# A change to a kernel

A Trainium2 kernel in Tile. Each change is traced through the code before it is run; then its result is given, and at the end why.

## The inputs

From the reference program:

~~~python
D_MODEL = 1024
BATCH = 1
SEQ = 512
DEPTH = 1
CHUNK = 64
QBLK = 128
A_QBLK = CHUNK
HEAD_DIM = 64
A_HEADS = 8
A_DIM = A_HEADS * HEAD_DIM
IDX_HEADS = 8
IDX_DIM = 64
TOPK_MAX = 256
B_HEADS = 8
B_DIM = B_HEADS * HEAD_DIM
C_HEADS = 4
C_HEAD_DIM = 128
C_DIM = C_HEADS * C_HEAD_DIM
N_MEM = 256
N_BRANCH = 3
D_FF = ((8 * D_MODEL // 3 + 255) // 256) * 256
REL_BUCKETS = 32
REL_MAX_DIST = 128
EPS = 1e-6
SPLIT_SIZES = (A_DIM, A_DIM, A_DIM, IDX_HEADS * IDX_DIM, IDX_DIM, IDX_HEADS,
               B_DIM, B_DIM, B_DIM, C_DIM, N_BRANCH * D_MODEL)
N_IN = sum(SPLIT_SIZES)
DEPTH_2 = 2
N_A = DEPTH_2 // 2
N_B = DEPTH_2 - N_A
PLE_DIM = 256
ROPE_THETA = 10000.0
A_HEADS_2 = 4
A_DQK = 128
A_DV = 256
A_QK = A_HEADS_2 * A_DQK
A_VW = A_HEADS_2 * A_DV
A_CONV = 4
A_CHUNK = 64
A_COLS = 2 * A_QK + 3 * A_VW + 2 * A_HEADS_2
B_KV_HEADS = 4
B_HD = 128
DILATED_GROUPS = ((128, 1), (512, 4), (2048, 16))
B_GROUPS = len(DILATED_GROUPS)
B_QW = B_GROUPS * B_KV_HEADS * B_HD
def setup_inputs(seed=0):
    out = dict(first_inputs(seed))
    for name, value in second_inputs(seed + 1).items():
        if name != "x":
            out[name + "_2"] = value
    return out
def setup_inputs(seed=0):
    import zlib
    import numpy as np
    out = dict(_drawn_inputs(seed))
    spreads = {}
    factors = {'b_gate': 8.0,
     'g_mem': 8.0,
     'g_mix_post': 3.319,
     'g_ffn_pre': 3.147,
     'g_ffn_post': 4.719,
     'hnorm_a_2': 3.598,
     'norm_kv_2': 8.0,
     'knorm_2': 8.0,
     'norm_b_2': 8.0,
     'qnorm_b_2': 8.0,
     'ple_norm_2': 7.307}
    for name, (base, spread) in spreads.items():
        noise = np.random.default_rng([zlib.crc32(name.encode()), seed]).standard_normal(out[name].shape)
        drawn = base * np.exp(spread * noise) if base else spread * noise
        out[name] = __import__('jax').numpy.asarray(drawn.astype(out[name].dtype))
    for name, factor in factors.items():
        out[name] = (out[name] * factor).astype(out[name].dtype)
    return out
~~~

## The kernel

This version passes the check below. Parts that the changes do not touch are left out, as marked.

~~~python
import math
from contextlib import ExitStack
import numpy as np
import concourse.bass as bass
import concourse.tile as tile
from concourse import mybir
from concourse import bass_isa
F32 = mybir.dt.float32
F32R = mybir.dt.float32r
BF = mybir.dt.bfloat16
AF = mybir.ActivationFunctionType
OP = mybir.AluOpType
PSUM = bass.MemoryType.PSUM
RMAX = bass_isa.ReduceOp.max
T = 512
# ... lines 16 to 63 left out
class K:
# ... lines 65 to 74 left out
    def mark(s, name):
        pass
# ... lines 77 to 91 left out
    def mm(s, out, l, r, start=False, stop=False):
        s.nc.tensor.matmul(out, l, r, start=start, stop=stop, skip_group_check=True)
    def mm3(s, out, l, r, start=False, stop=False):
        s.mm(out, l[0], r[0], start=start)
        s.mm(out, l[0], r[1])
        s.mm(out, l[1], r[0], stop=stop)
# ... lines 98 to 123 left out
    def w(s, *spec):
        if spec not in s.ready:
            s.pre(*spec)
        return s.ready.pop(spec)
    def blk(s, u, b, m=128):
        return (u[0][:, b * m:(b + 1) * m], u[1][:, b * m:(b + 1) * m])
    def fm_g(s, spec, xs, evac, n=T, m=128):
        u = s.w(*spec)
        ps = s.dps.tile([128, T], F32, name="dps")
        for k in range(8):
            s.mm3(ps[:m, :n], s.blk(u, k, m), (xs[0][:, k, :n], xs[1][:, k, :n]), k == 0, k == 7)
            if k == 3:
                yield
        evac(ps)
        yield
    def fm(s, *args, **kw):
        for _ in s.fm_g(*args, **kw):
            pass
    def fm4_g(s, wname, c0s, xs, evac, nk=8, mid=None, banks=None):
        with ExitStack() as c:
            if banks:
                pt = banks()
                pss = [pt[:, T * i:T * i + T] for i in range(4)]
            else:
                pp = s.pool("fm4", 4, PSUM, ctx=c)
                pss = [pp.tile([128, T], F32, name="fm4") for _ in range(4)]
            g = mid() if mid else iter(())
            for kk in range(nk // 2):
                u = s.w("fm4", wname, tuple(c0s), kk)
                for k2 in range(2):
                    k = 2 * kk + k2
                    for m in range(4):
                        s.mm3(pss[m], s.blk(u, 4 * k2 + m), (xs[0][:, k], xs[1][:, k]), k == 0, k == nk - 1)
                    if k >= 3:
                        next(g, None)
                    yield
            s.drain(g)
            for m in range(4):
                evac(m, pss[m])
# ... lines 163 to 165 left out
    def with_mid(g, mid):
        h = mid()
        for n, _ in enumerate(g):
            if n >= 3:
                next(h, None)
            yield
    @staticmethod
    def weave(main, fill):
        for n in main:
            for _ in range(n):
                next(fill, None)
    @staticmethod
    def drain(g):
        for _ in g:
# ... lines 180 to 192 left out
    def ssq(s, src, n=T):
        nc = s.nc
        with ExitStack() as c:
# ... lines 196 to 204 left out
            S = s.tmp.tile([128, T], F32, name="t512")[:, :n]
# ... lines 206 to 209 left out
    def rstd_g(s, S, n, D, bcp=None, cols=True):
        nc = s.nc
        nt = n // 128
        ps = s.aps.tile([128, T], F32, name="aps")
        bc = (bcp or s.bcp).tile([128, T], F32, name="bc")
        if not cols:
            s.mm(ps[:, :n], s.cst("ones"), S, True, True)
            s.act(bc[:, :n], ps[:, :n], AF.Ln, scale=1.0 / D, bias=s.epsc)
            s.act(bc[:, :n], bc[:, :n], AF.Exp, scale=-0.5)
            yield
            return bc, None
        for t in range(nt):
            s.mm(ps[:, t:t + 1], S[:, 128 * t:128 * t + 128], s.cst("ones")[:, 0:1], True, True)
# ... lines 223 to 231 left out
        nc.vector.tensor_copy(bc[:, :n], ps2[:, :n])
        return bc, cl
    def rstd_from(s, *args, **kw):
        g = s.rstd_g(*args, **kw)
        try:
            while True:
                next(g)
# ... lines 239 to 254 left out
    def setup(s):
# ... lines 256 to 265 left out
        s.bcp = s.pool("bc", 2)
        s.dps = s.pool("dps", 3, PSUM)
# ... lines 268 to 270 left out
        s.xs = (xsp.tile([128, 8, T], F32R, name="xh"), xsp.tile([128, 8, T], F32R, name="xl"))
        s.h = hp.tile([128, 8, T], F32, name="h")
        s.vecs = s.const.tile([128, NV], F32, name="vecs")
        s.csts = s.const.tile([128, NCST], F32, name="csts")
        s.mhalf = s.const.tile([128, 4], F32, name="mhalf")
        nc.gpsimd.memset(s.mhalf, -0.5)
        s.epsc = s.const.tile([128, 1], F32, name="epsc")
        nc.gpsimd.memset(s.epsc, EPS)
        s.identb = s.const.tile([128, 128], BF, name="identb")
        s.sticknegb = s.const.tile([128, 128], BF, name="sticknegb")
        s.chunknegb = s.const.tile([128, 128], BF, name="chunknegb")
    def mixers(s):
        nc, A = s.nc, s.A
        with ExitStack() as ph:
            s.gp = s.pool("gates", 1, ctx=ph)
            s.yp = s.pool("y", 1, ctx=ph)
            s.y32 = s.pool("y32", 2, ctx=ph)
            nc.sync.dma_start(s.vecs, A["vec"])
            x = s.h
            iq = [1536 + 128 * m for m in range(4)]
            nc.sync.dma_start(x[:, 0, :], A["x"][:, 0, :])
            s.pre("fm4", "w_in", tuple(iq), 0)
            for k in range(1, 8):
                nc.sync.dma_start(x[:, k, :], A["x"][:, k, :])
            nc.sync.dma_start(s.csts, A["cst"])
            nc.vector.tensor_copy(s.identb, s.cst("ident"))
            nc.vector.tensor_copy(s.sticknegb, s.cst("stickneg"))
            nc.vector.tensor_copy(s.chunknegb, s.cst("chunkneg"))
            s.xsplit(x, "g_mix_pre")
            s.merged = s.h
            with ExitStack() as ia:
                s.idxp = s.pool("idx", 1, ctx=ia)
                s.dsa_mem(x, iq)
                with ExitStack() as br:
                    s.stick_branch(br)
                s.dsa_topk()
                with ExitStack() as br:
                    s.dsa_branch(br)
            if s.dbg: s.dbg("merged", s.merged)
            s.mark("wout")
            for k in range(8):
                s.split(s.xs[0][:, k], s.xs[1][:, k], s.merged[:, k])
            for k in range(8):
                nc.sync.dma_start(s.h[:, k, :], A["x"][:, k, :])
            r = s.gp.tile([128, 8, T], F32, name="G")
            S = [None]
            s.fm4("w_out", [128 * m for m in range(4)], s.xs, lambda m, ps: s.post_ev(r, S, m, ps))
            for m in range(4, 8):
                s.fm(("fm", "w_out", 128 * m, 128), s.xs, lambda ps: s.post_ev(r, S, m, ps))
            s.ple_proj(0, lambda: s.post_norm(r, S, "g_mix_post"))
        if s.dbg: s.dbg("x1", s.h)
    def post_ev(s, r, S, m, ps, prev=None):
        nc = s.nc
        if prev is None:
            nc.scalar.activation(r[:, m], ps, AF.Copy)
        else:
            nc.vector.tensor_tensor(r[:, m], ps, prev, op=OP.add)
        if S[0] is None:
            S[0] = s.bcp.tile([128, T], F32, name="bc")
            nc.scalar.activation(S[0], r[:, m], AF.Square)
        else:
            t = s.tmp.tile([128, T], F32, name="t512")
            nc.scalar.activation(t, r[:, m], AF.Square)
            nc.vector.tensor_tensor(S[0], S[0], t, op=OP.add)
    def post_norm(s, r, S, g):
        nc = s.nc
        s.mark("postnorm")
        bc, _ = s.rstd_from(S[0], T, 1024, cols=False)
        for k in range(8):
            t = s.tmp.tile([128, T], F32, name="t512")
            nc.vector.scalar_tensor_tensor(t, r[:, k], s.vec(g, k), bc, op0=OP.mult, op1=OP.mult)
            nc.gpsimd.tensor_tensor(s.h[:, k], s.h[:, k], t, op=OP.add)
    def gates_g(s, b, G):
        nc = s.nc
        for m in range(8):
            yield from s.fm_g(("fm", "w_in", 4168 + 1024 * b + 128 * m, 128), s.xs,
                              lambda ps: nc.vector.tensor_tensor(G[:, m], ps, s.bc, op=OP.mult))
    def gates_sigmoid(s, b, G):
        s.table(SIGM)
        for m in range(8):
            s.act(G[:, m], G[:, m], AF.Sigmoid, bias=s.vec("b_gate", 8 * b + m))
        s.table(EXPLN)
# ... lines 353 to 365 stand in the diff
                    t = s.tmp.tile([128, T], F32, name="t512")
                    nc.vector.tensor_tensor(t, ps, G[:, m], op=OP.mult)
                    nc.gpsimd.tensor_tensor(s.merged[:, m], s.merged[:, m], t, op=OP.add)
    def ynew(s):
        return (s.yp.tile([128, 4, T], F32R, name="yh"), s.yp.tile([128, 4, T], F32R, name="yl"))
    def tokmajor_g(s, xs, wspecs, evac, ntt=4):
        with ExitStack() as c:
            pp = s.pool("vps", ntt, PSUM, ctx=c)
            pss = [pp.tile([128, T], F32, name="vps") for _ in range(ntt)]
            for kk in range(4):
                u = s.w(*wspecs, kk)
                for k2 in range(2):
                    k = 2 * kk + k2
                    w = (u[0][:, 512 * k2:512 * k2 + 512], u[1][:, 512 * k2:512 * k2 + 512])
                    for t in range(ntt):
                        x = (xs[0][:, k, 128 * t:128 * t + 128], xs[1][:, k, 128 * t:128 * t + 128])
                        s.mm3(pss[t], x, w, k == 0, k == 7)
                    yield
            for t in range(ntt):
                evac(t, pss[t])
    def stack(s, S, src):
        nc = s.nc
        for hh in range(2):
            r, o = slice(64 * hh, 64 * hh + 64), slice(64 - 64 * hh, 128 - 64 * hh)
            nc.scalar.activation(S[hh][r], src[r], AF.Copy)
            nc.vector.tensor_tensor(S[hh][o], src[r], S[hh][r].bitcast(F32), op=OP.subtract)
    def dup(s, DH, DL, src):
        nc = s.nc
        for hh in range(2):
            r, o = slice(64 * hh, 64 * hh + 64), slice(64 - 64 * hh, 128 - 64 * hh)
            nc.scalar.activation(DH[r, hh], src[r], AF.Copy)
            nc.vector.tensor_copy(DH[o, hh], DH[r, hh].bitcast(F32))
            nc.vector.tensor_tensor(DL[r, hh], src[r], DH[r, hh].bitcast(F32), op=OP.subtract)
            nc.vector.tensor_copy(DL[o, hh], DL[r, hh].bitcast(F32))
    def dsa_mem(s, x, iqc):
        nc, A = s.nc, s.A
        ip = s.idxp
        s.mark("index")
        s.pool_share = 0.5
        s.score = [None] + [ip.tile([128, 128 * (t + 1)], F32, name="score%d" % t) for t in (1, 2, 3)]
        s.maskb = [s.chunknegb] + [ip.tile([128, 128 * (t + 1)], BF, name="mask%d" % t) for t in (1, 2, 3)]
        with ExitStack() as br:
            mp = s.pool("mem", 1, ctx=br)
            mkT = mp.tile([128, 4, 256], F32, name="mkT")
            mv = mp.tile([128, 2, T], F32, name="mv")
            cq = mp.tile([128, 4, T], F32, name="cq")
            mstat = {}
            with ExitStack() as c:
                wk = s.pool("iw", 2, ctx=c)
                one = s.pool("iw1", 1, ctx=c)
                iqs = [one.tile([128, T], F32R, name="iqs%d" % h) for h in range(8)]
                def ev(m, ps):
                    q = wk.tile([128, T], F32, name="q")
                    nc.vector.tensor_tensor(q, ps, s.bc, op=OP.mult)
                    s.stack(iqs[2 * m:2 * m + 2], q)
                def mid():
                    s.bc, s.cols = yield from s.rstd_g(S, T, 1024)
                S = s.ssq(x)
                s.fm4("w_in", iqc, s.xs, ev, mid=mid)
                ikh = one.tile([128, T], F32R, name="ikh")
                ikl = one.tile([128, T], F32R, name="ikl")
                iw = one.tile([128, 32], F32, name="iw")
                iwT = one.tile([8, T], F32, name="iwT")
                def ev(ps):
                    k32 = wk.tile([128, T], F32, name="q")
                    nc.vector.tensor_tensor(k32[0:64], ps[0:64], s.bc[0:64], op=OP.mult)
                    nc.vector.tensor_tensor(k32[64:128], ps[0:64], s.bc[0:64], op=OP.mult)
                    s.split(ikh, ikl, k32)
                    nc.vector.scalar_tensor_tensor(iwT, ps[64:72], 8 ** -0.5, s.bc[64:72], op0=OP.mult, op1=OP.mult)
                s.fm(("fm", "w_in", 2048, 72), s.xs, ev, m=72)
                mh, ml = s.ynew()
                mh = mh.rearrange("p a (b n) -> p (a b) n", b=2)
                ml = ml.rearrange("p a (b n) -> p (a b) n", b=2)
                mem = s.gp.tile([128, 8, T], F32, name="G")[:, :, :256]
# ... lines 440 to 445 stand in the diff
                        nc.scalar.activation(mv[:, t], ps, AF.Copy, scale=mstat["c"][:, t:t + 1])
                    def mid():
                        mstat["b"], mstat["c"] = yield from s.rstd_g(Sm, 256, 1024, bcp=mp)
                    yield from s.with_mid(s.tokmajor_g((mh, ml), ("tm", "w_mem_kv", 512), ev, 2), mid)
                    for h in range(4):
# ... lines 451 to 459 stand in the diff
                        nc.tensor.transpose(pt[:, 8 * t:8 * t + 8], iwT[:, 128 * t:128 * t + 128],
                                            s.cst("ident")[0:8, 0:8])
                    nc.vector.tensor_copy(iw, pt[:, :32])
                    for h in range(8):
                        for t in (3, 2, 1):
                            n = 128 * (t + 1)
                            sp = sps.tile([128, T], F32, name="sps")
                            l = iqs[h][:, 128 * t:128 * t + 128]
                            s.mm(sp[:, :n], l, ikh[:, :n], start=True)
                            s.mm(sp[:, :n], l, ikl[:, :n], stop=True)
                            r = wk.tile([128, T], F32, name="r")
                            nc.scalar.activation(r[:, :n], sp[:, :n], AF.Relu, scale=0.125)
                            w = iw[:, 8 * t + h:8 * t + h + 1]
                            if h == 0:
                                nc.vector.tensor_scalar(s.score[t], r[:, :n], w, None, op0=OP.mult)
# ... lines 475 to 481 stand in the diff
                next(fill)
                s.weave(score_g(), fill)
                s.drain(fill)
                if s.dbg: s.dbg("score3", s.score[3])
            s.mark("mem")
            yh, yl = s.ynew()
            G = s.gp.tile([128, 8, T], F32, name="G")
            with ExitStack() as c:
                wk = s.pool("memw", 2, ctx=c)
                zps = s.pool("zps", 2, PSUM, ctx=c)
                ops = s.pool("ops", 2, PSUM, ctx=c)
                sc = 128 ** -0.5
                st = {}
                def logits(h):
                    z = wk.tile([128, 2, T], F32, name="z")
                    for m in range(2):
                        zp = zps.tile([128, T], F32, name="zps")
                        s.mm(zp, mkT[:, h, 128 * m:128 * m + 128], cq[:, h], True, True)
                        nc.scalar.activation(z[:, m], zp, AF.Copy)
                    mx = wk.tile([128, T], F32, name="mx")
                    nc.vector.tensor_tensor(mx, z[:, 0], z[:, 1], op=OP.max)
                    mb = wk.tile([128, T], F32, name="mb")
                    nc.gpsimd.partition_all_reduce(mb, mx, 128, RMAX)
                    for m in range(2):
                        nc.vector.tensor_tensor(z[:, m], z[:, m], mb, op=OP.subtract)
                    s.act(z, z, AF.Exp, scale=sc)
                    es = wk.tile([128, T], F32, name="es")
                    nc.gpsimd.tensor_tensor(es, z[:, 0], z[:, 1], op=OP.add)
                    st[h] = z, es
                def values(h):
                    e, es = st.pop(h)
                    op = ops.tile([128, T], F32, name="ops")
                    for m in range(2):
                        s.mm(op, mv[:, m, 128 * h:128 * h + 128], e[:, m], m == 0, m == 1)
                    dp = ops.tile([128, T], F32, name="ops")
                    s.mm(dp, s.cst("ones"), es, True, True)
                    rd = s.tmp.tile([128, T], F32, name="t512")
                    s.act(rd, dp, AF.Ln)
                    s.act(rd, rd, AF.Exp, scale=-1.0)
                    y = s.y32.tile([128, T], F32, name="y32")
                    nc.vector.tensor_tensor(y, op, rd, op=OP.mult)
                    if s.dbg: s.dbg("attC%d" % h, y)
                    s.split(yh[:, h], yl[:, h], y)
# ... lines 525 to 536 stand in the diff
    def dsa_topk(s):
        nc = s.nc
        for t in (1, 2, 3):
            n = 128 * (t + 1)
            w = s.score[t]
            nc.gpsimd.memset(w[0:64, n - 64:n], LOWEST)
            for it in range(16):
                m8 = s.small.tile([128, 8], F32, name="m8")
                nc.vector.max(m8, w)
                nc.vector.match_replace(w, m8, w, SENT)
            nc.vector.tensor_scalar(s.maskb[t], w, SENT, NEG, op0=OP.not_equal, op1=OP.mult)
    def stick_branch(s, br):
        nc = s.nc
        s.mark("stick")
        s.pool_share, s.hi_dve = 0.5, True
        vp = s.pool("bv", 1, ctx=br)
        v = vp.tile([128, 4, T], F32, name="v")
        keep = vp.tile([128, 1280], BF, name="keep")
        nc.gpsimd.memset(keep, 1.0)
        for c in (0, 256, 384, 768):
            nc.gpsimd.memset(keep[:, c:c + 1], 0.0)
# ... lines 558 to 572 stand in the diff
            KH = pr.tile([128, 2, T], F32R, name="KH")
            KL = pr.tile([128, 2, T], F32R, name="KL")
            pairs[j] = QS, KH, KL
            def evq(ps):
                q = s.tmp.tile([128, T], F32, name="t512")
                nc.vector.scalar_tensor_tensor(q, ps, 0.125, s.bc, op0=OP.mult, op1=OP.mult)
                s.stack(QS, q)
            def evk(ps):
                k = s.tmp.tile([128, T], F32, name="t512")
                nc.vector.tensor_tensor(k, ps, s.bc, op=OP.mult)
                s.dup(KH, KL, k)
            yield from s.fm_g(("fm", "w_in", 2120 + 128 * j, 128), s.xs, evq)
            yield from s.fm_g(("fm", "w_in", 2632 + 128 * j, 128), s.xs, evk)
        def logits(h):
            j, hh = divmod(h, 2)
            QS, KH, KL = pairs[j]
            zt = zpp.tile([128, 3 * T], F32, name="z")
            z = zt[:, :1280]
            for t in (3, 2, 0, 1):
                n = 128 * (t + 1)
                o = zt[:, QOFF[t]:QOFF[t] + n]
                q = QS[hh][:, 128 * t:128 * t + 128]
                s.mm(o, q, KH[:, hh, :n], start=t != 0)
                s.mm(o, q, KL[:, hh, :n])
                s.mm(o[:, n - 128:], s.sticknegb, s.identb, stop=True)
            e = wk.tile([128, 1280], F32, name="e")
            nc.scalar.activation(e, z, AF.Abs)
            s.act(e, e, AF.Exp, scale=-1.0)
            s.act(e, e, AF.Ln, bias=1.0)
            nc.vector.scalar_tensor_tensor(e, z, 0.0, e, op0=OP.max, op1=OP.add)
            c = wk.tile([128, 1280], F32, name="c")
            nc.vector.tensor_tensor_scan(c[:, ::-1], keep, e[:, ::-1], 0.0, op0=OP.mult, op1=OP.add)
            nc.vector.tensor_tensor(c, z, c, op=OP.subtract)
            s.act(c, c, AF.Exp)
            st[h] = c
        def transp(h):
            a = st[h]
            aT = w1.tile([128, 1280], F32, name="aT")
            for lo, n, ii, pool in ((0, 512, (0,), s.aps), (512, 512, (1, 3), s.dps), (1024, 256, (2,), s.dps)):
                ps = pool.tile([128, T], F32, name=("aps" if pool is s.aps else "dps"))
                for i in ii:
                    for t in range(i, 4):
                        c = TOFF[i] - lo + 128 * (t - i)
                        nc.tensor.transpose(ps[:, c:c + 128], a[:, QOFF[t] + 128 * i:QOFF[t] + 128 * i + 128],
                                            s.cst("ident"))
                nc.scalar.activation(aT[:, lo:lo + n], ps[:, :n], AF.Copy)
            st[h] = aT
        def values(h):
            j, hh = divmod(h, 2)
            a = st.pop(h)
            o = ops.tile([128, T], F32, name="o")
            for i in range(4):
                s.mm(o[:, 128 * i:], v[:, i, 128 * j:128 * j + 128], a[:, TOFF[i]:TOFF[i] + TW[i]], i == 0, i == 3)
            if hh == 0:
                ys[j] = s.y32.tile([128, T], F32, name="y32")
            r = slice(64 * hh, 64 * hh + 64)
            nc.scalar.activation(ys[j][r], o[r], AF.Copy)
            if hh:
                if s.dbg: s.dbg("attB%d" % j, ys[j])
                s.split(yh[:, j], yl[:, j], ys[j])
        def main():
            for h in range(8):
                logits(h)
                yield 2
                if h:
                    transp(h - 1)
# ... lines 639 to 646 stand in the diff
        def fill():
            g = s.gates_g(1, G)
            for j in range(1, 4):
                yield from proj(j)
                for _ in range(4):
# ... lines 652 to 660 stand in the diff
    def dsa_branch(s, br):
        nc, A = s.nc, s.A
        s.mark("dsa")
        s.pool_share, s.hi_dve = 0.5, False
        vp = s.pool("av", 1, ctx=br)
        v = vp.tile([128, 4, 4, 192], F32, name="v")
        nc.gpsimd.memset(v[:, :, :, 64:128], 1.0)
        def ev(t, ps):
            p4 = ps.rearrange("p (a b c) -> p a b c", a=4, b=2)
            for b in range(2):
                nc.scalar.activation(v[:, t, :, 128 * b:128 * b + 64], p4[:, :, b, :], AF.Copy,
# ... lines 672 to 686 stand in the diff
            QH = pr.tile([128, 2, T], F32R, name="QH")
            QL = pr.tile([128, 2, T], F32R, name="QL")
            pairs[j] = KS, QH, QL
            def evq(ps):
                q = s.tmp.tile([128, T], F32, name="t512")
                nc.vector.tensor_tensor(q, ps, s.bc, op=OP.mult)
                s.dup(QH, QL, q)
            def evk(ps):
                k = s.tmp.tile([128, T], F32, name="t512")
                nc.vector.tensor_tensor(k, ps, s.bc, op=OP.mult)
                s.stack(KS, k)
            yield from s.fm_g(("fm", "w_in", 128 * j, 128), s.xs, evq)
            yield from s.fm_g(("fm", "w_in", 512 + 128 * j, 128), s.xs, evk)
        def logits(h):
            j, hh = divmod(h, 2)
            KS, QH, QL = pairs[j]
            strip = wk.tile([128, T], F32, name="strip")
            nc.sync.dma_start(strip, A["relb"][h])
            zt = zpp.tile([128, 3 * T], F32, name="z")
            for i in (0, 1, 3, 2):
                zi = zt[:, TOFF[i]:TOFF[i] + TW[i]]
                k = KS[hh][:, 128 * i:128 * i + 128]
                s.mm(zi, k, QH[:, hh, 128 * i:], start=i != 3)
                s.mm(zi, k, QL[:, hh, 128 * i:])
                for t in range(i, 4):
                    s.mm(zi[:, 128 * (t - i):128 * (t - i) + 128],
                         s.maskb[t][:, 128 * i:128 * i + 128] if t else s.chunknegb, s.identb, stop=t == 3)
            l = wk.tile([128, 1280], F32, name="l")
            for i in range(4):
                sl = slice(TOFF[i], TOFF[i] + TW[i])
                nc.vector.scalar_tensor_tensor(l[:, sl], zt[:, sl], 0.125, strip[:, :TW[i]],
                                               op0=OP.mult, op1=OP.add)
            mx = w1.tile([128, T], F32, name="mx")
            nc.vector.tensor_copy(mx[:, :128], l[:, :128])
            nc.vector.tensor_tensor(mx[:, 128:], l[:, 128:512], l[:, 512:896], op=OP.max)
            nc.vector.tensor_tensor(mx[:, 256:], mx[:, 256:], l[:, 1024:1280], op=OP.max)
            nc.vector.tensor_tensor(mx[:, 384:], mx[:, 384:], l[:, 896:1024], op=OP.max)
            mb = wk.tile([128, T], F32, name="mb")
            nc.gpsimd.partition_all_reduce(mb, mx, 128, RMAX)
            for i in range(4):
                sl = slice(TOFF[i], TOFF[i] + TW[i])
                nc.vector.tensor_tensor(l[:, sl], l[:, sl], mb[:, 128 * i:], op=OP.subtract)
            s.act(l, l, AF.Exp)
            st[h] = l
        def values(h):
            j, hh = divmod(h, 2)
            a = st.pop(h)
            o = ops.tile([128, T], F32, name="o")
            for i in range(4):
                s.mm(o[:, 128 * i:], v[:, i, j, 64 * hh:64 * hh + 128], a[:, TOFF[i]:TOFF[i] + TW[i]],
                     i == 0, i == 3)
            if hh == 0:
                ys[j] = s.y32.tile([128, T], F32, name="y32")
            r, d = slice(64 * hh, 64 * hh + 64), slice(64 - 64 * hh, 128 - 64 * hh)
            rd = s.tmp.tile([128, T], F32, name="t512")
            s.act(rd[r], o[d], AF.Ln)
            s.act(rd[r], rd[r], AF.Exp, scale=-1.0)
            nc.vector.tensor_tensor(ys[j][r], o[r], rd[r], op=OP.mult)
            if hh:
                if s.dbg: s.dbg("attA%d" % j, ys[j])
                s.split(yh[:, j], yl[:, j], ys[j])
        def main():
            for h in range(8):
                logits(h)
                yield 3
                if h:
                    values(h - 1)
            yield 4
            values(7)
        def fill():
            g = s.gates_g(0, G)
            for j in range(1, 4):
                yield from proj(j)
                for _ in range(2):
# ... lines 761 to 768 stand in the diff
        s.up("w_up_a", yh, yl, G, False)
        s.pool_share = 0.0
    def ffn(s):
        nc = s.nc
        s.mark("ffn")
        xs = s.xs
        with ExitStack() as ph:
            fp = s.pool("f", 1, ctx=ph)
            rp = s.pool("fr", 1, ctx=ph)
            wk = s.pool("fw", 2, ctx=ph)
            s.xsplit(s.h, "g_ffn_pre")
            st = {}
            def mid():
                S = s.ssq(s.h)
                yield
                st["bc"] = (yield from s.rstd_g(S, T, 1024, cols=False))[0]
                s.table(SILU)
            r = rp.tile([128, 8, T], F32, name="r")
            S = [None]
            def gate(pg):
                g = wk.tile([128, T], F32, name="g")
                nc.vector.tensor_tensor(g, pg, st["bc"], op=OP.mult)
                s.act(g, g, AF.Silu)
                nc.gpsimd.tensor_tensor(g, g, st["bc"], op=OP.mult)
                return g
            for half in range(2):
                fh = fp.tile([128, 11, T], F32R, name="fh")
                fl = fp.tile([128, 11, T], F32R, name="fl")
                def act(i, g, pu):
                    f = wk.tile([128, T], F32, name="f")
                    nc.vector.tensor_tensor(f, pu, g, op=OP.mult)
                    s.split(fh[:, i], fl[:, i], f)
                i0 = 0
                gs = {}
                if half == 0:
                    def ev(m, ps):
                        if m < 2:
                            gs[m] = gate(ps)
                        else:
                            act(m - 2, gs[m - 2], ps)
                    s.fm4("w_ffn_in", [0, 128, 2816, 2944], xs, ev, mid=mid)
                    i0 = 2
                for i in range(i0, 11):
                    m = 11 * half + i
                    def evg(ps):
                        gs[i] = gate(ps)
                    s.fm(("fm", "w_ffn_in", 128 * m, 128), xs, evg)
                    s.fm(("fm", "w_ffn_in", 2816 + 128 * m, 128), xs, lambda ps: act(i, gs[i], ps))
                u = None
                for m in range(8):
                    ps = s.dps.tile([128, T], F32, name="dps")
                    for k in range(11):
                        b = 11 * m + k
                        if b % 8 == 0:
                            u = s.w("ffo", half, b // 8)
                        s.mm3(ps, s.blk(u, b % 8), (fh[:, k], fl[:, k]), k == 0, k == 10)
                    if half == 0:
                        nc.scalar.activation(r[:, m], ps, AF.Copy)
                    else:
                        s.post_ev(r, S, m, ps, r[:, m])
            s.table(EXPLN)
            s.ple_proj(1, lambda: s.post_norm(r, S, "g_ffn_post"))
        if s.dbg: s.dbg("x2", s.h)
    def mlstm(s):
        nc, A = s.nc, s.A
        s.mark("mlstm")
        xs = s.xs
        S = s.ssq(s.h)
        with ExitStack() as ph:
            qp = s.pool("mq", 1, ctx=ph)
            s.xsplit(s.h, "norm_a")
            st = {}
            def mid():
                st["bc"], st["cols"] = yield from s.rstd_g(S, T, 1024)
            qk = qp.tile([128, 8, T], F32, name="qk")
            v = qp.tile([128, 4, 1024], F32, name="v")
            nM = qp.tile([4, T], F32, name="M4")
            en = qp.tile([4, T], F32, name="en4")
            uc = qp.tile([128, 16], F32, name="uc")
            with ExitStack() as c3:
                cp = s.pool("cb", 2, ctx=c3)
                cb = [cp.tile([128, T + 4], F32, name="cb") for _ in range(2)]
                for i in range(2):
                    nc.gpsimd.memset(cb[i][:, 0:4], 0.0)
                def conv(m, ps):
                    c = cb[m % 2]
                    nc.vector.tensor_tensor(c[:, 4:], ps, st["bc"], op=OP.mult)
# ... lines 856 to 861 left out
                bc, cols = st["bc"], st["cols"]
                gp = s.pool("mg", 1, ctx=c3)
                ig, fg, e, one4, b, u = [gp.tile([4, T], F32, name="g%d" % i) for i in range(6)]
                def ev(ps):
                    nc.vector.tensor_tensor(ig, ps[0:4], bc[0:4], op=OP.mult)
                    nc.vector.tensor_scalar(ig, ig, s.vec("b_i")[0:4], None, op0=OP.add)
                    nc.vector.tensor_tensor(fg, ps[32:36], bc[32:36], op=OP.mult)
# ... lines 869 to 880 left out
                s.fm(("mg",), xs, ev, m=64)
                for m in range(4, 8):
                    s.fm(("fm2", "w_in_a_2", 128 * m, 128), xs, lambda ps: conv(m, ps))
# ... lines 884 to 896 left out
            for m in range(8):
                s.fm(("fm2", "w_in_a_2", 2048 + 128 * m, 128), xs,
                     lambda ps: nc.vector.tensor_tensor(o[:, m], ps, bc, op=OP.mult))
# ... lines 900 to 903 left out
            with ExitStack() as c2:
# ... lines 905 to 923 left out
                def weights(h):
                    E, Mb = hs[h]
                    zt = zpp.tile([128, 4 * T], F32, name="z")
                    for i in (0, 1, 3, 2):
                        s.mm(zt[:, TOFF[i]:TOFF[i] + TW[i]], qk[:, 4 + h, 128 * i:128 * i + 128], qk[:, h, 128 * i:],
# ... lines 929 to 936 left out
                def values(h):
                    E = hs[h][0]
                    for d in range(2):
                        nm = s.dps.tile([128, T], F32, name="dps")
                        for i in range(4):
                            s.mm(nm[:, 128 * i:], v[:, i, 256 * h + 128 * d:256 * h + 128 * d + 128],
                                 E[:, TOFF[i]:TOFF[i] + TW[i]], i == 0, i == 3)
                        nc.vector.tensor_tensor(o[:, 2 * h + d], nm, o[:, 2 * h + d], op=OP.mult)
                def norm(h):
                    _, ws, Mb = hs[h]
                    dn = s.aps.tile([128, T], F32, name="aps")
                    s.mm(dn, s.cst("ones"), ws, True, True)
# ... lines 949 to 959 left out
                def head_norm(h):
                    hb, _ = yield from s.rstd_g(hs.pop(h), T, 256, cols=h >= 2)
# ... lines 962 to 970 left out
                def main():
# ... lines 972 to 988 left out
                    next(g)
                    norm(3)
                    next(out)
                    s.drain(g)
                    finish((4, 5))
                    next(out)
                    next(out)
                    g = head_norm(3)
                    next(out)
                    next(g)
                    next(out)
# ... lines 1000 to 1004 left out
                def fill():
                    for m in range(8):
                        yield from s.fm_g(("fm2", "w_in_a_2", 3072 + 128 * m, 128), xs,
                                          lambda ps: nc.vector.tensor_tensor(z[:, m], ps, bc, op=OP.mult))
                out = s.fm4_g("w_out_a_2", [128 * m for m in range(4)], xs, ev,
                              banks=lambda: zpp.tile([128, 4 * T], F32, name="z"))
                s.weave(main(), fill())
            for m in range(4, 8):
                s.fm(("fm2", "w_out_a_2", 128 * m, 128), xs, lambda ps: ev(m, ps))
            s.table(EXPLN)
        if s.dbg: s.dbg("h1", s.h)
    def ple_proj(s, l, between):
        nc, A = s.nc, s.A
        s.mark("plep")
        with ExitStack() as ph:
# ... lines 1020 to 1026 left out
            for g in range(2):
                u = s.w("plew", l, g)
                for mm in range(4):
                    m = 4 * g + mm
                    ps = s.dps.tile([128, T], F32, name="dps")
                    for k in range(2):
                        s.mm3(ps, s.blk(u, 2 * mm + k), (ph_[:, k], pl_[:, k]), k == 0, k == 1)
# ... lines 1034 to 1038 left out
    def ple(s, l):
        nc, A = s.nc, s.A
        s.mark("ple%d" % l)
        with ExitStack() as ph:
# ... lines 1043 to 1048 left out
            S = s.ssq(s.h)
            st = {}
            def mid():
                st["bc"] = (yield from s.rstd_g(S, T, 1024, cols=False))[0]
                s.table(SIGM)
            def ev(m, ps):
                g = wk.tile([128, T], F32, name="g")
                nc.vector.tensor_tensor(g, ps, st["bc"], op=OP.mult)
# ... lines 1057 to 1062 left out
            for m in range(4, 8):
                s.fm(("pleg", l, m), xs, lambda ps: ev(m, ps))
# ... lines 1065 to 1067 left out
    def dilated(s):
        nc, A = s.nc, s.A
        s.mark("dil")
        xs = s.xs
        s.pool_share = 0.5
        S = s.ssq(s.h)
        with ExitStack() as ph:
# ... lines 1075 to 1087 left out
            def rope(ps, g, dst, dstp, x, sq):
                nc.vector.tensor_tensor(x, ps, st["bc"], op=OP.mult)
                nc.scalar.activation(sq, x, AF.Square)
                def rest():
                    a = s.aps.tile([128, T], F32, name="aps")
                    s.mm(a, s.cst("ones"), sq, True, True)
# ... lines 1094 to 1113 left out
            def mid():
                st["bc"], st["cols"] = yield from s.rstd_g(S, T, 1024)
            with ExitStack() as c:
# ... lines 1117 to 1121 left out
                for _ in s.tokmajor_g(xs, ("tm2", "w_kv_2", 512), lambda t, ps: nc.scalar.activation(
# ... lines 1123 to 1126 left out
            bc = st["bc"]
# ... lines 1128 to 1142 left out
            def q_g(h, g):
                n = 0
                for _ in s.fm_g(("fm2", "w_in_b_2", 512 * g + 128 * h, 128), xs, lambda ps: qev(h, g, ps)):
# ... lines 1146 to 1149 left out
            def z_g(m):
                n = 0
                for _ in s.fm_g(("fm2", "w_in_b_2", 1536 + 128 * m, 128), xs,
                                lambda ps: nc.vector.tensor_tensor(zsb[:, m], ps, bc, op=OP.mult)):
# ... lines 1154 to 1157 left out
            def fill():
                for h in range(1, 4):
                    for g in range(3):
                        yield from q_g(h, g)
                    if h == 2:
                        yield from z_g(0)
                for m in range(1, 4):
                    yield from z_g(m)
# ... lines 1166 to 1170 left out
            def logits(h):
                q1, q23 = qt[h]
                zt = zpp.tile([128, 4 * T], F32, name="z")
                for i in range(4):
                    n = 256 if i < 3 else 128
                    s.mm(zt[:, 256 * i:256 * i + n], kT[:, h, 128 * i:128 * i + 128], q1[:, 128 * i:128 * i + n],
                         start=i in (0, 2), stop=True)
                for c in range(4):
                    s.mm(zt[:, 1024 + 256 * c:1280 + 256 * c], kTp[:, h, 128 * c:128 * c + 128],
# ... lines 1180 to 1213 left out
            def values(h):
                a, a23, ws = hs.pop(h)
                ot = s.dps.tile([128, T], F32, name="dps")
                hsl = slice(128 * h, 128 * h + 128)
                for i in range(4):
                    n = 256 if i < 3 else 128
                    s.mm(ot[:, 128 * i:128 * i + n], v[:, i, hsl], a[:, 256 * i:256 * i + n], i == 0, i == 3)
                oc = s.dps.tile([128, T], F32, name="dps")
                for c in range(4):
                    s.mm(oc[:, 128 * c:128 * c + 128], vq[:, c, hsl], a23[:, 128 * c:128 * c + 128], c == 0, c == 3)
                dn = s.aps.tile([128, T], F32, name="aps")
                s.mm(dn, s.cst("ones"), ws, True, True)
# ... lines 1226 to 1233 left out
            def main():
# ... lines 1235 to 1254 left out
                next(out)
                next(out)
                values(3)
                finish(3)
                next(out)
# ... lines 1260 to 1265 left out
            f = fill()
            s.weave(main(), f)
            s.pool_share = 0.0
            for j in (2, 3):
                u = s.w("rows2", "w_out_b_2", j)
                for mm in range(2):
                    m = 2 * j + mm
                    ps = s.dps.tile([128, T], F32, name="dps")
                    for k in range(4):
                        s.mm3(ps, s.blk(u, 4 * mm + k), (xs[0][:, k], xs[1][:, k]), k == 0, k == 3)
                    ev(m, ps)
        if s.dbg: s.dbg("h3", s.h)
def unit_array(inp, spec):
    kind = spec[0]
    out = np.zeros((128, 1024), np.float32)
    if kind in ("fm", "fm2", "pleg"):
# ... lines 1282 to 1291 left out
    elif kind in ("rows", "rows2"):
# ... lines 1293 to 1357 left out
def kernel(**inputs):
    import concourse.bacc as _bacc
    import concourse.tile as _tile
    from concourse.bass_utils import run_bass_kernel_spmd as _run
# ... lines 1362 to 1371 left out
~~~

## The check

Each version is built for the chip and then run in the instruction-level simulator with its race detector on. The run must end, and the outputs must be finite and agree with the reference within bounds. A version can fail by a data race, a semaphore race, a deadlock, NaN or inf, wrong values, a read of memory that it has not written, or a refusal by the build. The simulator fills memory that was never written with NaN and refuses most reads of bytes that still belong to an earlier tile. Tile gives a tile its slot at its first write; tiles of one tag take their slots in the order in which the code first writes them, while other ready work may be reordered; a deadlock over slots is found when the kernel is built.

## Change 1, to the kernel above

~~~diff
--- before.py
+++ after.py
@@ -353,13 +353,21 @@
     def up(s, wname, yh, yl, G, first):
         nc = s.nc
         s.mark("up")
+        us, pss = {}, {}
+        def prods(m, ks):
+            if m // 2 not in us:
+                us[m // 2] = s.w("rows", wname, m // 2)
+            if m not in pss:
+                pss[m] = s.dps.tile([128, T], F32, name="dps")
+            for k in ks:
+                s.mm3(pss[m], s.blk(us[m // 2], 4 * (m % 2) + k), (yh[:, k], yl[:, k]), k == 0, k == 3)
+        for m in range(3):
+            prods(m, range(3))
         for j in range(4):
-            u = s.w("rows", wname, j)
             for mm in range(2):
                 m = 2 * j + mm
-                ps = s.dps.tile([128, T], F32, name="dps")
-                for k in range(4):
-                    s.mm3(ps, s.blk(u, 4 * mm + k), (yh[:, k], yl[:, k]), k == 0, k == 3)
+                prods(m, (3,) if m < 3 else range(4))
+                ps = pss[m]
                 if first:
                     nc.vector.tensor_tensor(s.merged[:, m], ps, G[:, m], op=OP.mult)
                 else:
@@ -440,6 +448,9 @@
                 nc.sync.dma_start(mem, A["mem"])
                 s.xsplit(mem, "g_mem", 256, to=(mh, ml))
                 Sm = s.ssq(mem, 256)
+                def cq_g(h):
+                    return s.fm_g(("fm", "w_in", 3656 + 128 * h, 128), s.xs,
+                                  lambda ps: nc.vector.tensor_tensor(cq[:, h], ps, s.bc, op=OP.mult))
                 def mem_g():
                     s.mark("mem")
                     def ev(t, ps):
@@ -451,9 +462,8 @@
                         yield from s.fm_g(("fm", "w_mem_kv", 128 * h, 128), (mh, ml),
                                           lambda ps: nc.vector.tensor_tensor(mkT[:, h], ps[:, :256],
                                                                              mstat["b"][:, :256], op=OP.mult), 256)
-                    for h in range(4):
-                        yield from s.fm_g(("fm", "w_in", 3656 + 128 * h, 128), s.xs,
-                                          lambda ps: nc.vector.tensor_tensor(cq[:, h], ps, s.bc, op=OP.mult))
+                    yield from cq_g(0)
+                    yield from cq_g(1)
                 def score_g():
                     pt = s.aps.tile([128, T], F32, name="aps")
                     for t in range(4):
@@ -475,7 +485,8 @@
                             else:
                                 nc.vector.scalar_tensor_tensor(s.score[t], r[:, :n], w, s.score[t],
                                                                op0=OP.mult, op1=OP.add)
-                        yield 2
+                            if t < 3:
+                                yield 1
                 sps = s.pool("sps", 2, PSUM, ctx=c)
                 fill = mem_g()
                 next(fill)
@@ -525,12 +536,16 @@
                 def main():
                     for h in range(4):
                         logits(h)
-                        yield 3
+                        yield 4
                         if h:
                             values(h - 1)
-                    yield 3
+                    yield 4
                     values(3)
-                fill = s.gates_g(2, G)
+                def fill_g():
+                    yield from cq_g(2)
+                    yield from cq_g(3)
+                    yield from s.gates_g(2, G)
+                fill = fill_g()
                 s.weave(main(), fill)
                 s.drain(fill)
         s.yC, s.GC = (yh, yl), G
@@ -558,15 +573,11 @@
         s.drain(s.tokmajor_g(s.xs, ("tm", "w_in", 3144),
                              lambda t, ps: nc.scalar.activation(v[:, t], ps, AF.Copy, scale=s.cols[:, t:t + 1])))
         s.gates_sigmoid(2, s.GC)
-        s.up("w_up_c", s.yC[0], s.yC[1], s.GC, True)
-        s.mark("stick")
         pr = s.pool("bp", 2, ctx=br)
         wk = s.pool("bw", 2, ctx=br)
         w1 = s.pool("bw1", 1, ctx=br)
         zpp = s.pool("zps", 1, PSUM, ctx=br)
         ops = s.pool("ops", 1, PSUM, ctx=br)
-        yh, yl = s.ynew()
-        G = s.gp.tile([128, 8, T], F32, name="G")
         pairs, st, ys = {}, {}, {}
         def proj(j):
             QS = [pr.tile([128, T], F32R, name="QS%d" % i) for i in range(2)]
@@ -639,8 +650,7 @@
                 yield 1
                 if h:
                     values(h - 1)
-                yield h % 2
-            yield 2
+            yield 4
             transp(7)
             yield 1
             values(7)
@@ -652,9 +662,11 @@
                     yield next(g)
             yield from g
         s.drain(proj(0))
+        s.up("w_up_c", s.yC[0], s.yC[1], s.GC, True)
+        s.mark("stick")
+        yh, yl = s.ynew()
+        G = s.gp.tile([128, 8, T], F32, name="G")
         f = fill()
-        next(f)
-        next(f)
         s.weave(main(), f)
         s.drain(f)
         s.yB, s.GB = (yh, yl), G
@@ -672,15 +684,11 @@
                                      scale=s.cols[:, t:t + 1])
         s.drain(s.tokmajor_g(s.xs, ("tm", "w_in", 1024), ev))
         s.gates_sigmoid(1, s.GB)
-        s.up("w_up_b", s.yB[0], s.yB[1], s.GB, False)
-        s.mark("dsa")
         pr = s.pool("ap", 2, ctx=br)
         wk = s.pool("aw", 2, ctx=br)
         w1 = s.pool("aw1", 1, ctx=br)
         zpp = s.pool("zps", 1, PSUM, ctx=br)
         ops = s.pool("ops", 1, PSUM, ctx=br)
-        yh, yl = s.ynew()
-        G = s.gp.tile([128, 8, T], F32, name="G")
         pairs, st, ys = {}, {}, {}
         def proj(j):
             KS = [pr.tile([128, T], F32R, name="KS%d" % i) for i in range(2)]
@@ -761,8 +769,11 @@
                     yield next(g)
             yield from g
         s.drain(proj(0))
+        s.up("w_up_b", s.yB[0], s.yB[1], s.GB, False)
+        s.mark("dsa")
+        yh, yl = s.ynew()
+        G = s.gp.tile([128, 8, T], F32, name="G")
         f = fill()
-        next(f)
         s.weave(main(), f)
         s.drain(f)
         s.gates_sigmoid(0, G)
~~~

### Trace

1. Hunks in order.
 - `up`: products split through `prods`; three "dps" tiles are open at once and two "rows" units are held.
 - `cq_g`: defined in `dsa_mem`; `mem_g` now makes only `cq_g(0)` and `cq_g(1)`.
 - `score_g`: `yield 2` per head becomes `yield 1` for t = 2 and t = 1.
 - memory-attention `main`/`fill_g`: 4 instead of 3 fill steps; `cq_g(2)`, `cq_g(3)` go first in the fill.
 - `stick_branch`: `up`, `ynew`, `G` move after `drain(proj(0))`; the two `next(f)` go; `yield h % 2` goes; the final `yield 2` becomes `yield 4`.
 - `dsa_branch`: the same move of `up`; one `next(f)` goes.

2. `up`: can the three open tiles jam the tag "dps"? The pool is `s.pool("dps", 3, PSUM)`. The first writes are pss[0], pss[1], pss[2], so all three slots are taken. At j=0 the k=3 product closes pss[0] and the vector multiply reads it. m=1 and m=2 go likewise. pss[3] is first written after those three reads have been issued, and its slot is pss[0]'s, freed by m=0's read. m=7 makes the eighth tile in the same rotation. No open tile waits on a later one.

3. `up` accumulation: k==0 carries start, k==3 carries stop, and `mm3` gives start to its first product only. The interleaved groups lie in separate tiles of one bank each ([128, 512] fp32 is 2 KiB). The Trainium skill's PSUM page says a starting matmul clears the written bits of its own bank and written quadrants only, so pss[1]'s start leaves pss[0]'s partial sum alone.

4. Units: m=0 and m=1 use us[0], m=2 and m=3 use us[1], and blocks 4*(m%2)+k match the old 4*mm+k. us[0] and us[1] live together. The ring's depth and `pre` are in left-out lines, so nothing is concluded from it.

5. `cq` for h=2 and 3: written before `logits(2)` reads it? `fm_g` yields at k==3 and again after `evac(ps)`, hence two steps each. After `logits(0)` come four steps: steps 1-2 write cq[:,2], steps 3-4 write cq[:,3]. `logits(1)` needs cq[:,1], which the earlier `s.drain(fill)` over `mem_g` completed. `cq` is in pool "mem", opened under `br`, still open. `h` is a parameter of `cq_g`, so the lambda binds correctly. `s.bc` is the tile that `gates_g` also reads at this point. This closes on the order of the steps.

6. `score_g`: t runs 3, 2, 1, so two single yields per head replace one of 2; 16 steps in all. `mem_g` has 4 + 8 + 4 = 16 yields; the initial `next(fill)` and the drain cover the rest.

7. Moved `up` in `stick_branch`: do the new `yh`, `yl`, `G` collide with `s.yC`, `s.GC` in the one-slot pools? `proj(0)` writes neither. `up` reads the old ones, and the new tiles are first written by the fill and `values` afterwards. The closures look up `G`, `yh`, `yl` at run time, after the assignment. The "vps" pool of four banks closes inside `tokmajor_g` before "zps" and "ops" open. Closed.

8. `stick_branch` fill count: is every `proj(j)` complete before `logits(2*j)`? `proj(j)` is two `fm_g`, 4 steps: the query's evac at the second, the key's at the fourth. After each come 4 gate steps by `yield next(g)` in `range(4)`. So proj(1) takes steps 1-4, gates 5-8, proj(2) 9-12, gates 13-16, proj(3) 17-20.

9. Old main: 2 initial steps, then 2 + 1 + h%2 per head. Before `logits(4)`: 2 + 12 + 2 = 16, at least 12. Before `logits(6)`: 2 + 18 + 3 = 23, at least 20. The old counts leave room.

10. New main: no initial steps, 2 + 1 = 3 per head. The new `yield 4` stands at the indentation of `for h`, so it runs once, after head 7.
 - Before `logits(2)`: 6 steps, 4 needed.
 - Before `logits(4)`: 12 steps, exactly 12 needed; the twelfth runs `evk` before it yields.
 - Before `logits(6)`: 18 steps, 20 needed. Two are missing.

11. State at `logits(6)`: step 17 ran the start of `proj(3)`, which made `QS`, `KH`, `KL` and set `pairs[j] = QS, KH, KL`, so the dictionary lookup succeeds. Step 18 ran `evq`, so `QS` is written. Steps 19 and 20 hold the key product and `evk`, whose `s.dup(KH, KL, k)` is the only writer of `KH` and `KL`. `logits(6)` (j=3, hh=0) issues `s.mm(o, q, KH[:, hh, :n], ...)` and the `KL` product for t = 3, 2, 0, 1 in code that precedes that writer.

12. Can Tile's dependency tracking save it? Dependencies follow the order in which the code issues accesses. The read comes first, so `evk`'s write is ordered after it, if at all, as a write after a read. The new `KH` has no write before the read. Pool "bp" has 2 buffers, so its slot is the one that held proj(1)'s `KH`, used by heads 2 and 3. The bytes read are thus unwritten for this tile or still proj(1)'s. That is certain on every schedule. The finite values of proj(1) would also be wrong keys, but the simulator refuses such a read first.

13. `dsa_branch`: proj(1) ends at step 4, proj(2) at 10, proj(3) at 16, with 2 gate steps between. Main gives 3 per head: 6, 12 and 18 steps before heads 2, 4, 6. All suffice without the initial `next(f)`.

14. Weighing: one fault, in `stick_branch`. Removing `next(f)` twice and `yield h % 2` leaves 18 steps where 20 are needed, so `logits(6)` reads `KH` and `KL` of pair 3 before any write. The forecast is a refused read of memory never written for that tile; a build-time refusal or a slot deadlock over the unplaced tile is the less likely form of the same fault.

Verdict before the run: it reads memory that it has not written, or goes out of bounds (chance of passing: 4 in 100).

### Result

The version read memory that it had not written, or went out of bounds.

~~~text
RuntimeError: Attempt to read data for sbuf tensor KH_2197 (id: 264) accessed memory that's potentially conflicting with
  - KH_1705 (line 584, 
~~~

## Trying a fix

Steps 10 to 12 found this fault: the message's `KH_2197` is pair 3's tile, read by `logits(6)`, and `KH_1705`, whose line 584 is cited, is pair 1's in the shared slot. The message is cut there. Two fewer gate steps before `proj(3)` supply the shortfall and keep the new main.

~~~diff
--- before.py
+++ after.py
@@ -659,5 +659,5 @@
             for j in range(1, 4):
                 yield from proj(j)
-                for _ in range(4):
+                for _ in range(3):
                     yield next(g)
             yield from g
~~~

With three gate steps between projections, `proj(1)`, `proj(2)` and `proj(3)` end at steps 4, 11 and 18. `main` has taken 6, 12 and 18 before heads 2, 4 and 6, so each `evk` precedes its reader, the last with nothing to spare. The fill keeps 28 steps, and slots are reused only after heads that have been issued. The remaining risk is a fault in `dsa_branch`, which the failed run never reached, or in the left-out unit ring. Chance of passing: 90 in 100.

The patched version passed the check.

The run confirms that `range(3)` lets the pair-3 keys be written before `logits(6)`, and the check found no second fault behind it; it was not run on a chip. The patch cures the fault rather than quieting the check: it adds no wait, only moves one gate step from behind `proj(1)` and one from behind `proj(2)` to the end of the fill. The new `main` stays whole; `logits(6)` has no step to spare.

## Why change 1 failed

The rule comes from the code: `weave` advances the fill by the number that `main` yields, and in the changed version nothing else makes `proj(j)`, for j from 1 to 3, finish before `logits(2 * j)`; `proj(0)` is drained beforehand. The passing kernel was protected by `next(f)` twice and `yield h % 2`: 2 + 18 + 3 = 23 steps. A chip would be harmed too: by the code, head 6 would multiply pair 3's queries with bytes that are not pair 3's keys (not run).

The trace in hindsight. The forecast was right. Step 10 decided it, and steps 11 and 12 carried it to the unwritten `KH` and its slot. The counts of steps 9, 10 and 13 hold on recounting. One count is false: step 6 gives `mem_g` 4 + 8 + 4 = 16 yields, but the `yield` of `tokmajor_g` stands inside the loop over `k2`, so there are 8 + 8 + 4 = 20. The conclusion of step 6 stands, because `s.drain(fill)` runs what the 2 + 16 advances leave.

Step 4 left the unit ring open because its lines are left out; the patched version keeps the same `up`, so its build and simulator run met no fault there. That run likewise bears out steps 2 and 7 in the simulator.

To carry over. When a change alters yields or initial `next` calls in a woven pair of generators, recount for every consumer, the last pair included, the fill steps taken before it against the step at which its last operand is written. A dictionary entry set when the tile is made does not show that the tile has been written.
